# A change to a kernel

A Trainium2 kernel in raw Bass. Each change is traced through the code before it is run; then its result is given, and at the end why.

## The inputs

From the reference program:

~~~python
D_MODEL = 1024
BATCH = 1
SEQ = 256
DEPTH = 2
CHUNK = 64
PE_DIM = 256
EPS = 1e-6
M_HEADS = 4
M_DK = 256
M_DV = 256
M_QK = M_HEADS * M_DK
M_V = M_HEADS * M_DV
CONV_K = 4
R_HEADS = 4
R_DK = 256
R_DV = 512
R_QK = R_HEADS * R_DK
R_V = R_HEADS * R_DV
ROPE_BASE = 10000.0
D_FF = 4 * D_MODEL
IN_SIZES = (M_QK, M_QK, M_V, M_V, M_HEADS, M_HEADS, R_QK, R_QK, R_V, R_V, D_MODEL, D_MODEL)
N_IN = M_QK * 2 + M_V * 2 + M_HEADS * 2 + R_QK * 2 + R_V * 2 + D_MODEL * 2
F_GATE_OFFSET = M_QK * 2 + M_V * 2 + M_HEADS
GLA_HEADS = 4
GLA_VW = D_MODEL // 2
GLA_DV = GLA_VW // GLA_HEADS
GLA_KW = GLA_VW // 2
GLA_DK = GLA_KW // GLA_HEADS
GLA_LORA = 16
GLA_TAU = 16.0
GLA_CHUNK = 64
RWKV_W = D_MODEL - GLA_VW
RWKV_HEAD = 64
RWKV_HEADS = RWKV_W // RWKV_HEAD
RWKV_W_LORA = 32
RWKV_A_LORA = 32
RWKV_G_LORA = 96
RWKV_LNX_EPS = 64e-5
ATT_HEADS = 8
ATT_HEAD = D_MODEL // ATT_HEADS
IDX_HEADS = 8
IDX_DIM = 64
TOPK_MAX = 256
Q_BLOCK = 128
ROPE_THETA = 10000.0
NEG = -1e30
def setup_inputs(seed=0):
    out = dict(first_inputs(seed))
    for name, value in second_inputs(seed + 1).items():
        if name != "x":
            out[name + "_2"] = value
    return out
def setup_inputs(seed=0):
    import zlib
    import numpy as np
    out = dict(_drawn_inputs(seed))
    spreads = {}
    factors = {'conv_b': 5.812,
     'norm3_g': 3.933,
     'gla_a_b_2': 4.439,
     'gla_norm_g_2': 4.668,
     'rwkv_w2_2': 8.0,
     'rwkv_a0_2': 3.334,
     'rwkv_lnx_g_2': 2.856,
     'rwkv_lnx_b_2': 5.013}
    for name, (base, spread) in spreads.items():
        noise = np.random.default_rng([zlib.crc32(name.encode()), seed]).standard_normal(out[name].shape)
        drawn = base * np.exp(spread * noise) if base else spread * noise
        out[name] = __import__('jax').numpy.asarray(drawn.astype(out[name].dtype))
    for name, factor in factors.items():
        out[name] = (out[name] * factor).astype(out[name].dtype)
    return out
~~~

## The kernel

This version passes the check below. Parts that the changes do not touch are left out, as marked.

~~~python
from contextlib import ExitStack
import numpy as np
import concourse.bass as bass
from concourse import mybir
F32 = mybir.dt.float32
F32R = mybir.dt.float32r
U32 = mybir.dt.uint32
ALU = mybir.AluOpType
ACT = mybir.ActivationFunctionType
AXX = mybir.AxisListType.X
P = 128
D = 1024
S = 256
# ... lines 14 to 28 left out
           ("ffb1", 4, 2), ("ffb2", 2, 4), ("peg", 2, 2)]
CHUNK, TILE = {}, {}
_c = _t = 0
for _name, _n, _per in ORDER_A:
    for _i in range(_n):
        CHUNK[_name, _i] = _c
        TILE[_name, _i] = _t
        _c, _t = _c + 1, _t + _per
CHUNKS_A, TILES_A = _c, _t
PER_CHUNK = {_name: _per for _name, _n, _per in ORDER_A}
assert CHUNKS_A % 2 == 0 and TILES_A % RAW == 0
BY_ACT = ("mqk", "rqk", "ffa1", "ffb1")
TAKEN = []
for _name, _n, _ in ORDER_A:
    for _i in range(_n):
        TAKEN.append((_name in BY_ACT, 1 + sum(a == (_name in BY_ACT) for a, _ in TAKEN)))
ROW_OF = {}
ROW_CHUNK = []
for _name, _n, _gains in (("mv", 2, 0), ("mo", 2, 1), ("gm", 2, 0), ("rv", 4, 0), ("rg", 4, 1), ("gr", 2, 0), ("ffb2", 2, 0)):
    for _i in range(_n):
        ROW_OF[_name, _i] = len(ROW_CHUNK)
        ROW_CHUNK += [CHUNK[_name, _i]] * (1 + _gains)
ROWS_A = len(ROW_CHUNK)
GAIN_ROWS = {ROW_OF[_name, _i] + 1: _n + _i + 1 for _name, _n, _of in (("mo", 0, 2), ("rg", 2, 4)) for _i in range(_of)}
RROW = 4
assert ROWS_A % RROW == 0
COL = {}
_c = 0
for _name, _n in (("norm1", 8), ("norm2", 8), ("norm3", 8), ("bmqk", 16), ("brqk", 16), ("convw", 64), ("convb", 16),
                  ("bff1", 32), ("gatew", 64)):
    COL[_name] = _c
    _c += _n
COLS_A = _c
T_H, T_YM, T_YR, T_MG, T_H2, T_H3 = 0, 4, 8, 16, 20, 24
CONST_A = {}
_c = 0
for _name, _n in (("cum", P), ("ones", P), ("mask", P), ("decay", HEADS * 384), ("cos", S), ("sin", S), ("headsel", HEADS * P),
                  ("one", 1)):
    CONST_A[_name] = (_c, _n)
    _c += _n
CONSTS_A = _c
CHUNK_T = 64
LEVELS = 6
CONST_B = {}
_c = 0
for _name, _n in (("same_head", P), ("upto", P), ("strict_upto", 2 * CHUNK_T), ("diag2", 2 * P),
                  ("levels", LEVELS * CHUNK_T), ("eye64", CHUNK_T), ("level0_t", CHUNK_T), ("keep", S), ("half", 2),
                  ("iota", P), ("causal", TT * S), ("cos128", TT * 64), ("sin128", TT * 64),
                  ("ln_eps", 1), ("lnx_eps", 1), ("one", 1)):
    CONST_B[_name] = (_c, _n)
    _c += _n
CONSTS_B = _c
CONST_EVEN = CONST_B["iota"][0]
CONST_LEAD = CONST_B["cos128"][0]
SMALL = 64
LEAD = 496
EVEN, EVEN_OUT, ODD, ODD_OUT = 0, 12, 148, 156
PEER_Q, PEER_UV = (16, 160), (20, 164)
TILES_B = 292
ALPHA = (2 * LAYERS) ** 0.25
LN_EPS, LNX_EPS = 1e-5, 64e-5
GH, GDK, GDV = 4, 64, 128
RH, RN = 8, 64
EW = 512
AH, AD = 8, 128
IH, ID = 8, 64
SELECT = 64
KEYS, PH, PK = 128, 8, 16
JH = KEYS // 2
PAIRS = JH // 2
GT = 4
HOT = 3
GROUPS = S // GT
EXPERT_PAIRS = 2 * PAIRS
HELD = 48
EARLY = EXPERT_PAIRS - HELD
HELD_J = 2 * HELD
LATE_J = KEYS - HELD_J
SETS = 16
SET_GROUPS = GROUPS // SETS
# ... lines 109 to 116 stand in the diff
for _p in range(FIRST_GATED, LAST_GATED + 1):
    _units = (7, UNITS - 1) if _p == FIRST_GATED else (3, 9) if _p == LAST_GATED else (4, 9, UNITS - 1)
    GROUPS_IN[_p] = [(_u, _g + _i) for _i, _u in enumerate(_units)]
    _g += len(_units)
assert _g == GROUPS
PAIRS_BEFORE = {_h: _p + (_u == UNITS - 1) for _p in GROUPS_IN for _u, _h in GROUPS_IN[_p]}
PAIR_OF = {_h: _p for _p in GROUPS_IN for _, _h in GROUPS_IN[_p]}
TOKENS_BEFORE = [GT * sum(PAIRS_BEFORE[_h] <= _p for _h in range(GROUPS)) for _p in range(EXPERT_PAIRS)]
WEIGHED = [_p for _p in range(EXPERT_PAIRS) if TOKENS_BEFORE[_p]]
def mid_groups(p):
    return [g for u, g in GROUPS_IN.get(p, ()) if u < UNITS - 1]
def end_groups(p):
    return [g for u, g in GROUPS_IN.get(p, ()) if u == UNITS - 1]
def hidden_at(p):
    return p if p < HELD else p + EARLY
def output_at(o):
    return HELD + o if o < EARLY else EXPERT_PAIRS + o
def expert_at(q):
    if q < HELD or EXPERT_PAIRS <= q < EXPERT_PAIRS + EARLY:
        n = q if q < HELD else q - EARLY
        return "hidden", n, n if n < PAIRS else n + PAIRS
    n = q - HELD if q < EXPERT_PAIRS else q - EXPERT_PAIRS
    return "output", n, n + PAIRS if n < PAIRS else n + 2 * PAIRS
ECOL = {}
_c = 0
for _name, _n in (("mu_side", 2), ("mu", 12), ("gla_a_b", 2), ("w0", 4), ("a0", 4), ("k_k", 4), ("k_a", 4), ("r_k", 4)):
    ECOL[_name] = _c
    _c += _n
ECOLS = _c
ORDER_B = [("gqk", EVEN, 1, "act"), ("gv", EVEN + 2, 1, "act"), ("gg", EVEN + 4, 1, "act"), ("r", EVEN + 6, 1, "act"),
           ("k", EVEN + 8, 1, "act"), ("v", EVEN + 10, 1, "act"), ("eout", EVEN_OUT, 2, "dve"), ("pq0", PEER_Q[0], 2, "act"),
           ("oqi", ODD, 1, "dve"), ("okv", ODD + 2, 1, "dve"), ("oq", ODD + 4, 2, "dve"), ("oout", ODD_OUT, 2, "dve"),
           ("pq1", PEER_Q[1], 2, "act")]
CHUNK_B, TILE_B, READ_B = {}, {}, []
for _name, _t, _n, _by in ORDER_B:
    for _i in range(_n):
# ... lines 153 to 159 stand in the diff
for _t in range(TILES_B):
    _by = _t in MIX_LO_BY_POOL or any(_t - _first in LO_BY_POOL for _first in PEER_UV)
    _counts[_by] += 1
    LO_COUNT[_t] = (_by, _counts[_by])
LORA = 1024
G2, W2 = (slice(0, 96), slice(0, EW)), (slice(96, 128), slice(0, EW))
GA2, A2 = (slice(0, 32), slice(EW, EW + 256)), (slice(32, 64), slice(EW, 2 * EW))
EROW = {"gla_g": slice(0, GDV), "lnx_g": slice(GDV, GDV + EW), "lnx_b": slice(GDV + EW, GDV + 2 * EW)}
EROWS = GDV + 2 * EW
HALVES = tuple(slice(t * P, (t + 1) * P) for t in range(TT))
FT = EW // P
GP = GH // 2
CH = P // CHUNK_T
A_LAYER = {"conv_done": 8, "decay_ready": 4, "ff_hi": 8, "ff_lo": 8, "floor_ready": 1, "fm_ready": 1, "gate_mm": 5,
           "gated": 14, "gi_ready": 1, "gw_split": 2, "gz_ready": 1, "half_done": 3, "hstd_ready": 2, "lf_ready": 1,
           "lnf_ready": 1, "m_ready": 1, "merged_ready": 2, "mmask_ready": 4, "pe_mm": 1, "read_act": 16, "read_dve": 28,
           "rqk_ready": 4, "ry_read": 4, "score_done": 8, "sq_ready": 8, "stats_ready": 2, "std_ready": 6, "t_hi": 28,
           "t_lo": 28, "tap_ready": 8, "trans_done": 28, "weighed_ready": 8, "xn_ready": 6, "y_done": 8, "y_ready": 6}
def steps(*names):
    return {name: i + 1 for i, name in enumerate(names)}
EVEN_PE = steps("side", "la", "w", "a", "g", "scores", "keys", "kv", "o")
EVEN_ACT = steps("side", "gates", "lnexp", "w", "a", "decays", "keys", "copied", "std")
EVEN_DVE = steps("side", "la", "cumsum", "decayed", "scores", "states", "gla")
CHUNKS = TT * CH
LEVEL_STEPS = [f"{s}{n}" for n in range(LEVELS) for s in "xd"]
RW_PE = steps("bonus", "norm", "nat", "lr", "x0", *LEVEL_STEPS[2:], "z", "y")
RW_ACT = steps("decays", "norm", "nat", "z", "std")
RW_DVE = steps("cumsum", "bonus", "norm", "tilde", "lr", *LEVEL_STEPS, "stats")
ODD_PE = steps("it", "index0", "index1", "qt0", "qt1", "L00", "L10", "qt2", "qt3", "L01", "L11", "T00", "T01", "T10", "T11",
               "O00", "O10", "O01", "O11")
ODD_ACT = steps("it", "index0", "index1", "qt0", "qt1", "qt2", "qt3", "E00", "E01", "E10", "E11", "C00", "C01", "C10", "C11")
ODD_DVE = steps("turned", "kib", "rope", "G00", "G01", "G10", "G11", "N00", "N01", "N10", "N11")
UNITS_BY_HEADS = ((0, 0), (1, 0), (0, 1), (1, 1))
class Order:
    def __init__(self, eng, own):
        self.eng, self.own, self.count = eng, own, {}
    def __call__(self, ins, signal=None):
        s = self.own if signal is None else signal
        self.count[s] = self.count.get(s, 0) + 1
        ins.then_inc(s, 1)
        self.eng.wait_ge(s, self.count[s])
    def also(self, ins):
        self.count[self.own] = self.count.get(self.own, 0) + 1
        ins.then_inc(self.own, 1)
    def done(self, signal):
        self.count[signal] = self.count.get(signal, 0) + 1
        self.eng.sem_inc(signal, 1)
    def settle(self):
        self.eng.wait_ge(self.own, self.count[self.own])
class Common:
    def __init__(self, nc, ctx, weights):
        def sb(name, shape, dt=F32):
            return ctx.enter_context(nc.sbuf_tensor(name, shape, dt))
        def sem(name):
            return ctx.enter_context(nc.semaphore(name))
        self.weights = weights
        self.raw = sb("raw", [P, RAW, TW])
        self.w_hi = sb("w_hi", [P, SPLIT, TW], F32R)
        self.w_lo = sb("w_lo", [P, SPLIT, TW], F32R)
        self.x = sb("x", [P, TT, D])
        self.lead = sb("lead", [P, LEAD])
        self.act_hi = sb("act_hi", [P, KD, S], F32R)
        self.act_lo = sb("act_lo", [P, KD, S], F32R)
        self.ident = self.lead[:, 0:P]
        self.small = self.lead[:, P:P + SMALL]
        self.const_lead = self.lead[:, P + SMALL:P + SMALL + CONSTS_B - CONST_LEAD]
        self.psum = [ctx.enter_context(nc.psum_tensor(f"bank{b}", [P, CW], F32)) for b in range(8)]
        self.raw_loaded = [sem(f"raw_loaded{r}") for r in range(RAW)]
        self.hi_ready = sem("hi_ready")
        self.lo_ready = sem("lo_ready")
        self.tile_used = sem("tile_used")
        self.x_ready = sem("x_ready")
        self.out_stored = sem("out_stored")
def first_block(nc, ctx, m, x_in, rows, cols, bgate, p_t, w_pe, final_row, identity, consts_a):
    raw, w_hi, w_lo, x, act_hi, act_lo, ident, psum = m.raw, m.w_hi, m.w_lo, m.x, m.act_hi, m.act_lo, m.ident, m.psum
    raw_loaded, hi_ready, lo_ready, tile_used, x_ready = m.raw_loaded, m.hi_ready, m.lo_ready, m.tile_used, m.x_ready
    def sb(name, shape, dt=F32, stack=ctx):
        return stack.enter_context(nc.sbuf_tensor(name, shape, dt))
    def sem(name):
        return ctx.enter_context(nc.semaphore(name))
# ... lines 240 to 1122 left out
def second_block(nc, ctx, m, base, erows, ecols, lora_w, side_w, keys, ln_rows, consts_b, spill, out):
    raw, w_hi, w_lo, x, act_hi, act_lo, ident, psum = m.raw, m.w_hi, m.w_lo, m.x, m.act_hi, m.act_lo, m.ident, m.psum
    raw_loaded, hi_ready, lo_ready, tile_used = m.raw_loaded, m.hi_ready, m.lo_ready, m.tile_used
    V, A = nc.vector, nc.scalar
    total = base + TILES_B
    def sb(name, shape, dt=F32, stack=ctx):
        return stack.enter_context(nc.sbuf_tensor(name, shape, dt))
# ... lines 1130 to 1181 left out
    kp = sb("kp", [P, FT, S], F32, rw)
    kt = sb("kt", [P, FT, S], F32, rw)
    cw = sb("cw", [P, FT, S], F32, rw)
    pm = sb("pm", [P, FT, S], F32, rw)
    bt = sb("bt", [P, FT, S], F32, rw)
    ar = sb("ar", [P, FT, 2, S], F32, rw)
    lrb = sb("lrb", [P, TT, 2, FT, 2, CHUNK_T], F32, rw)
    lrk = sb("lrk", [P, TT, 2, FT, 2, CHUNK_T], F32, rw)
    dt_ = sb("dt_", [P, TT, 2, FT, CHUNK_T], F32, rw)
    s_all = sb("s_all", [P, CHUNKS - 1, FT, P], F32, rw)
    gap3 = sb("gap3", [P, TT * EW + FT], F32, rw)
    rnorm = sb("rnorm", [P, TT, RH], F32, rw)
    rstat = sb("rstat", [P, TT, RH, 2], F32, rw)
    rkind = sb("rkind", [P, FT, 2], F32, rw)
    bonus = sb("bonus", [P, TT, RH], F32, rw)
    r6 = sb("r6", [P, RH, 6], F32, rw)
    rw.close()
    even.close()
    def by_half(buf):
        return buf[:, :, :].rearrange("p f s -> p (f s)").rearrange("p (t e f s) -> p t e f s", t=TT, e=2, f=FT)
    def nat_of(buf):
        return buf[:, :, :].rearrange("p f s -> p (f s)").rearrange("p (t n) -> p t n", t=TT)
    sq = sgw
    nat = {"a": nat_of(cw), "b": nat_of(pm), "k": nat_of(pinv), "v": nat_of(sgw)}
    dd, xx = by_half(asig), by_half(kk)
    zz, tat, uu = nat_of(asig), bt, nat_of(kt)
    norm = ymix[:, :, EW:2 * EW]
    fade = [nat_of(buf)[:, t, :].rearrange("p (f s) -> p f s", f=FT) for buf, t in ((kp, 0), (kp, 1), (kk, 0))]
    centred = nat_of(cw)
    odd = ExitStack()
    ln_row_mix = sb("ln_row_mix", [P, 2, D], F32, odd)
    qn = sb("qn", [P, TT, D], F32, odd)
    qin_ = sb("qidx", [P, TT, IH * ID], F32, odd)
    kn = sb("kn", [P, TT, AD], F32, odd)
    vn = sb("vn", [P, TT, AD], F32, odd)
    kid = sb("kid", [P, TT, 2 * ID], F32, odd)
    wi = sb("wi", [P, TT, IH], F32, odd)
    rtmp = sb("rtmp", [P, 2, CW // 2], F32, odd)
    q_t = sb("q_t", [P, AH, S], F32, odd)
    qi_t = sb("qi_t", [P, IH // 2, S], F32, odd)
    k_t = sb("k_t", [P, S], F32, odd)
    kib = sb("kib", [P, 2 * S], F32, odd)
    rel = sb("rel", [P, TT, IH, S], F32, odd)
    score = sb("score", [P, TT, S], F32, odd)
    madd = sb("madd", [P, TT, S], F32, odd)
    logit = sb("logit", [P, AH, S], F32, odd)
    pt = sb("pt", [P, AH, TT, P], F32, odd)
    amax = sb("amax", [P, TT, AH], F32, odd)
    asum = sb("asum", [P, TT, AH], F32, odd)
    top8 = sb("top8", [P, 8], F32, odd)
    logit_at, pt0 = (rel[:, 0, :, 0:P], logit), rel[:, 0, :, P:S]
    odd.close()
    peer = ExitStack()
    hid = sb("hid", [P, HELD_J, S], F32, peer)
    pairs_of = lambda n, count: hid[:, 2 * n:2 * n + 2 * count, :]
    ss = tuple(pairs_of(32 + 4 * t, 4).rearrange("p j s -> p (j s)").rearrange("p (c n) -> p c n", n=KEYS) for t in range(TT))
    pq, keys_sb = pairs_of(40, 4), pairs_of(44, 4)
    hot = pq.rearrange("p h s -> p (h s)").rearrange("p (h k a) -> p h k a", h=PH, k=PK)
    late = pairs_of(0, EARLY).rearrange("p j s -> p (j s)").rearrange("p (s j t) -> p s j t", s=SETS, j=LATE_J)
    ijg = sb("ijg", [P, 3, S], F32, peer)
    gating = ExitStack()
    hot_i = sb("hot_i", [P, HOT, GT, KEYS], F32, gating)
    hot_j = sb("hot_j", [P, HOT, GT, KEYS], F32, gating)
    staged = sb("staged", [P, 2, LATE_J, SET_T], F32, gating)
    gating.close()
    choosing = ExitStack()
    tops = sb("tops", [P, 2 * PH, PK], F32, choosing)
    topi = sb("topi", [P, 2 * PH, PK], U32, choosing)
    topf = sb("topf", [P, 2 * PH, PK], F32, choosing)
    best = sb("best", [P, TT, PH, PK], F32, choosing)
    pos = sb("pos", [P, PH, PK], U32, choosing)
    posab = sb("posab", [P, 2, PH * PK], U32, choosing)
    posf = sb("posf", [P, 2, PH * PK], F32, choosing)
    sel = sb("sel", [P, TT, 3, PH * PK], F32, choosing)
    gsum = sb("gsum", [P, TT * PH], F32, choosing)
    choosing.close()
    summing = ExitStack()
    c_hi = sb("c_hi", [P, 2, 2 * S], F32R, summing)
    c_lo = sb("c_lo", [P, 2, 2 * S], F32R, summing)
    ln_row_ffn = sb("ln_row_ffn", [P, 2, D], F32, summing)
    summing.close()
    peer.close()
    triple = ExitStack()
    under = sb("under", [P, (FIRST_GATED - 1) * 2 * S], F32, triple)
    w_hi3 = sb("w_hi3", [P, TW], F32R, triple)
    w_lo3 = sb("w_lo3", [P, TW], F32R, triple)
    triple.close()
    ln_rows_at = (ln_row_mix, ln_row_ffn, ln_row_mix, ln_row_ffn)
    buffer = {}
    before = {}
    holder = {}
    for _k in range(total):
        places = [_k - base - uv for uv in PEER_UV if 0 <= _k - base - uv < TRIPLE]
        buffer[_k] = places[0] % 3 if places else _k % SPLIT
        before[_k] = holder.get(buffer[_k])
        holder[buffer[_k]] = _k
    def hi_of(k):
        return w_hi3[:, :] if buffer[k] == SPLIT else w_hi[:, buffer[k], :]
    def lo_of(k):
        return w_lo3[:, :] if buffer[k] == SPLIT else w_lo[:, buffer[k], :]
    act_own, dve_own = sem("b_act_own"), sem("b_dve_own")
    b_const = sem("b_const")
    side_loaded = sem("side_loaded")
    even_loaded = sem("even_loaded")
    ln_loaded = sem("ln_loaded")
    lo_pool = sem("lo_pool")
    iota_ready = sem("iota_ready")
    keys_loaded = sem("keys_loaded")
    x_ready = m.x_ready
    tr_done = sem("b_tr_done")
    tr_hi = sem("b_tr_hi")
    tr_lo = sem("b_tr_lo")
    half_done = sem("b_half_done")
    side_hi_ready, side_lo_ready = sem("side_hi_ready"), sem("side_lo_ready")
    read_act, read_dve = sem("b_read_act"), sem("b_read_dve")
    shifted_done = sem("shifted_done")
    even_pe, even_act, even_dve = sem("even_pe"), sem("even_act"), sem("even_dve")
    rw_pe, rw_act, rw_dve = sem("rw_pe"), sem("rw_act"), sem("rw_dve")
    rw_out = sem("rw_out")
    chain_pe, chain_dve = sem("chain_pe"), sem("chain_dve")
    odd_pe, odd_act, odd_dve = sem("odd_pe"), sem("odd_act"), sem("odd_dve")
    att_hi, att_lo = sem("att_hi"), sem("att_lo")
    ln_var, ln_std = sem("ln_var"), sem("ln_std")
    s_done, s_read = sem("s_done"), sem("s_read")
    best_ready = sem("best_ready")
    exp_ready = sem("exp_ready")
    sel_ready = sem("sel_ready")
    sel_t, ijg_ready = sem("sel_t"), sem("ijg_ready")
    hot_eq = sem("hot_eq")
    hot_ready = sem("hot_ready")
    gates_done = sem("gates_done")
    gates_read = sem("gates_read")
    applied = sem("applied")
    weighed = sem("weighed")
    spilled = [sem(f"spilled{b}") for b in range(2)]
    reloaded = sem("reloaded")
    gelu_ready = sem("gelu_ready")
    c_hi_ready, c_lo_ready = sem("c_hi_ready"), sem("c_lo_ready")
    out_stored = m.out_stored
    def normed(n, t):
        return TT + TT * n + t + 1
    def wait_read(eng, c):
        by, count = READ_B[c]
        eng.wait_ge(read_act if by == "act" else read_dve, count)
    def wait_lo(eng, k):
        by_pool, count = LO_COUNT[k - base] if k >= base else (False, k + 1)
        eng.wait_ge(lo_pool if by_pool else lo_ready, count)
    block = ctx.enter_context(nc.Block())
    @block.sync
    def _(sp):
        def stream(first, end, source):
            for k in range(first, end):
                wait_lo(sp, k - RAW)
                sp.dma_start(raw[:, k % RAW, :], m.weights[source + k - first]).then_inc(raw_loaded[k % RAW], 16)
        at = base + RAW
        for layer in range(LAYERS):
            first = base + PEER_UV[layer]
            stream(at, first, at)
            for q in range(2 * EXPERT_PAIRS):
                k = first + q
                stream(k, k + 1, first + expert_at(q)[2])
                for s in range(SETS):
                    if q == PAIR_OF[SET_GROUPS * s + SET_GROUPS - 1] + RAW + 1:
                        sp.wait_ge(gates_read, GROUPS * layer + SET_GROUPS * (s + 1))
                        sp.dma_start(spill[s], staged[:, s % 2, :, :].rearrange("p j t -> p (j t)")).then_inc(spilled[s % 2], 16)
                    if q == output_at(s) + RAW:
                        if s == 0:
                            for b in range(2):
                                sp.wait_ge(spilled[b], 16 * (SETS // 2) * (layer + 1))
                        sp.wait_ge(c_lo_ready, EXPERT_PAIRS * layer + s + 1)
                        sp.dma_start(pairs_of(s, 1).rearrange("p j s -> p (j s)"), spill[s]).then_inc(reloaded, 16)
            at = first + 2 * EXPERT_PAIRS
        stream(at, total, at)
        for t in range(TT):
            sp.wait_ge(x_ready, normed(2 * LAYERS - 1, t))
            sp.dma_start(out[:, t, :], x[:, t, :]).then_inc(out_stored, 16)
        sp.wait_ge(out_stored, 16 * TT)
    @block.gpsimd
    def _(pool):
        pool.dma_start(side_raw[:, :, :], side_w).then_inc(side_loaded, 16)
        pool.dma_start(const_even[:, :], consts_b[:, 0:CONST_EVEN]).then_inc(b_const, 16)
        pool.dma_start(const_rest[:, :], consts_b[:, CONST_EVEN:CONST_LEAD]).then_inc(b_const, 16)
        pool.dma_start(const_lead, consts_b[:, CONST_LEAD:CONSTS_B]).then_inc(b_const, 16)
        pool.dma_start(lora[:, :], lora_w).then_inc(even_loaded, 16)
        pool.dma_start(ecol[:, :], ecols).then_inc(even_loaded, 16)
        pool.dma_start(erow[:, :], erows.partition_broadcast(P)).then_inc(even_loaded, 16)
        def ln_load(n):
            pool.dma_start(ln_rows_at[n][:, 0, :], ln_rows[2 * n].partition_broadcast(P)).then_inc(ln_loaded, 16)
            pool.dma_start(ln_rows_at[n][:, 1, :], ln_rows[2 * n + 1].partition_broadcast(P)).then_inc(ln_loaded, 16)
        def lo(k):
            pool.wait_ge(hi_ready, k + 1)
            nc.gpsimd.tensor_tensor(lo_of(k), raw[:, k % RAW, :], hi_of(k).bitcast(F32), ALU.subtract).then_inc(lo_pool, 1)
        pool.wait_ge(rw_pe, TT * RW_PE["z"])
        for k in MIX_LO_BY_POOL:
            lo(base + k)
        pool.wait_ge(tr_lo, 8)
        ln_load(0)
        pool.dma_start(keys_sb, keys[0]).then_inc(keys_loaded, 16)
        def peer_layer(layer):
            first, g0 = base + PEER_UV[layer], GROUPS * layer
            def weigh(g):
                pool.wait_ge(hot_eq, g0 + g + 1)
                at = hot_j[:, g % HOT, :, :]
                nc.gpsimd.tensor_tensor(at, at, ijg[:, 2, g * GT:(g + 1) * GT].unsqueeze(2).broadcast_to([P, GT, KEYS]), ALU.mult).then_inc(hot_ready, 1)
            for q in range(FIRST_GATED):
                if q in LO_BY_POOL:
                    lo(first + q)
            for g in range(HOT):
                weigh(g)
            for p in range(FIRST_GATED, LAST_GATED + 1):
                for g in mid_groups(p):
                    if g + HOT < GROUPS:
                        weigh(g + HOT)
                if p + 2 in LO_BY_POOL:
                    lo(first + p + 2)
                for g in end_groups(p):
                    if g + HOT < GROUPS:
                        weigh(g + HOT)
            pool.wait_ge(gates_done, GROUPS * (layer + 1))
            for b in range(2):
                pool.wait_ge(spilled[b], 16 * (SETS // 2) * (layer + 1))
            ln_load(2 * layer + 1)
        peer_layer(0)
        pool.wait_ge(x_ready, normed(1, TT - 1))
        ln_load(2)
        pool.wait_ge(att_lo, 2 * TT)
        pool.dma_start(keys_sb, keys[1]).then_inc(keys_loaded, 16)
        peer_layer(1)
    @block.tensor
    def _(pe):
        mm = nc.tensor.matmul
        def halves_of(ki, split):
            if split is not None and ki % 2 == 0:
                pe.wait_ge(tr_lo, split + ki // 2 + 1)
        wide_ident = ident.unsqueeze(1).broadcast_to([P, CW // P, P])
        def warm(bank, n):
            for _ in range(n):
                mm(psum[bank][:, :], ident, wide_ident, start=True, stop=True)
        def natural(name, i, tiles=(0, 1), split=None, half=None):
            c, k0 = CHUNK_B[name, i], base + TILE_B[name, i]
            if c >= 2:
                wait_read(pe, c - 2)
            for j in tiles:
                k = k0 + j
                pe.wait_ge(hi_ready, k + 1)
                apart = half is not None and j == 1
                for group in [(t,) for t in range(TT)] if apart else [tuple(range(TT))]:
                    for kk_ in range(KB):
# ... lines 1430 to 1672 left out
        def peer_layer(layer, split):
# ... lines 1674 to 1742 left out
            for p in range(HELD):
                hidden(p)
                if p == SELECTED:
# ... lines 1746 to 1753 left out
            for p in range(HELD, EXPERT_PAIRS):
# ... lines 1755 to 1838 left out
    def _(act):
# ... lines 1840 to 1961 left out
        def peer_layer(layer, t0):
# ... lines 1963 to 1987 left out
            def stage(g):
# ... lines 1989 to 1993 left out
                if n == 0 and s > 1:
                    act.wait_ge(spilled[s % 2], 16 * (SETS // 2 * layer + s // 2))
                A.activation(staged[:, s % 2, :, n * GT:(n + 1) * GT], src[:, HELD_J:KEYS, :], ACT.Copy).then_inc(gates_read, 1)
            def upper(o):
# ... lines 1998 to 2002 left out
                if o in (WEIGHED[0], HELD):
                    act.wait_ge(weighed, w0 + WEIGHED.index(HELD - 1 if o < HELD else EXPERT_PAIRS - 1) + 1)
                if o < HELD:
                    A.activation(c_hi[:, o % 2, :].rearrange("p (j s) -> p j s", j=2), pairs_of(o, 1), ACT.Copy).then_inc(c_hi_ready, 1)
                else:
                    n = 2 * (o - HELD)
                    A.activation(c_hi[:, o % 2, :].rearrange("p (j s t) -> p s j t", j=2, s=SETS), late[:, :, n:n + 2, :], ACT.Copy).then_inc(c_hi_ready, 1)
            split_hi(tile + 2)
            for q in range(2 * EXPERT_PAIRS):
                kind, n, _ = expert_at(q)
                if kind == "hidden":
                    for g in mid_groups(n):
                        stage(g)
                    if n == LAST_GATED:
# ... lines 2017 to 2028 left out
                if q == SELECTED - 2:
                    act.wait_ge(best_ready, layer + 1)
                    do(A.activation(best[:, :, :, :], best[:, :, :, :], ACT.Exp), exp_ready)
                if q == SELECTED:
# ... lines 2033 to 2084 left out
    def _(dve):
# ... lines 2086 to 2342 left out
        def peer_layer(layer, t0):
# ... lines 2344 to 2407 left out
            def weigh(p):
                dve.wait_ge(gelu_ready, p0 + p + 1)
                if p < HELD:
                    n = TOKENS_BEFORE[p]
                    at, src = pairs_of(p, 1)[:, :, 0:n], psum[4 + p % 2][:, :].rearrange("p (j s) -> p j s", j=2)[:, :, 0:n]
                else:
                    if p == HELD:
                        dve.wait_ge(reloaded, 16 * SETS * (layer + 1))
                    n = 2 * (p - HELD)
                    at, src = late[:, :, n:n + 2, :], psum[4 + p % 2][:, :].rearrange("p (j s t) -> p s j t", j=2, s=SETS)
                V.tensor_tensor(at, src, at, ALU.mult).then_inc(weighed, 1)
            def lower(o):
                dve.wait_ge(c_hi_ready, p0 + o + 1)
                if o < HELD:
                    halves = lambda ap: ap.rearrange("p (j s) -> p j s", j=2)
                    src = pairs_of(o, 1)
                else:
                    halves = lambda ap: ap.rearrange("p (j s t) -> p s j t", j=2, s=SETS)
                    n = 2 * (o - HELD)
# ... lines 2427 to 2436 left out
            split_lo(tile + FIRST_GATED)
# ... lines 2438 to 2440 left out
            for q in range(FIRST_GATED - 1, 2 * EXPERT_PAIRS):
                kind, n, _ = expert_at(q)
                if kind == "hidden":
                    for g in mid_groups(n):
                        apply(g)
                    if n == LAST_GATED:
                        lower(0)
                        lower(1)
                if q + 2 not in LO_BY_POOL and q < 2 * EXPERT_PAIRS - 1:
# ... lines 2450 to 2586 left out
def program(nc, x_in, weights, rows, cols, bgate, p_t, w_pe, final_row, identity, consts_a, erows, ecols, lora_w, side_w, keys, ln_rows,
            consts_b, out):
    ctx = ExitStack()
    with ctx:
        m = Common(nc, ctx, weights)
        spill = nc.dram_tensor("spill", (SETS, P, LATE_J * SET_T), F32, kind="Internal").ap()
# ... lines 2593 to 2732 left out
~~~

## The check

Each version is built for the chip and then run in the instruction-level simulator with its race detector on. The run must end, and the outputs must be finite and agree with the reference within bounds. A version can fail by a data race, a semaphore race, a deadlock, NaN or inf, wrong values, a read of memory that it has not written, or a refusal by the build. The simulator fills memory that was never written with NaN and refuses most reads of bytes that still belong to an earlier tile. The race detector takes semaphore waits and drains, with what follows from them, as order. Queue order serves between TensorE's matmuls and transposes, except in the row-tile case below; on another engine it does not order a compute instruction's write after an earlier compute instruction's read, whatever the distance. It also counts as data races, when nothing orders them, two engines on one PSUM bank and 32-partition quadrant, reads included; two matmuls from different row tiles of one tiling mode into one bank and quadrant; and two Pool instructions in which different Q7 cores both read or both write the same 16 partitions, the cores being counted from each operand's start partition. A wait on an engine's compute instruction covers its earlier compute instructions. Most reads of SBUF or PSUM bytes last written under another tensor's name are refused, padding included.

## Change 1, to the kernel above

~~~diff
--- before.py
+++ after.py
@@ -109,8 +109,8 @@
 SET_T = SET_GROUPS * GT
 GATE_BANKS = (6, 7, 1, 2, 3)
 TRIPLE = 21
-FIRST_GATED, LAST_GATED = 25, 46
-SELECTED = 23
+FIRST_GATED, LAST_GATED = 26, 47
+SELECTED = FIRST_GATED - 2
 UNITS = 2 * KD
 GROUPS_IN = {}
 _g = 0
@@ -153,7 +153,7 @@
         CHUNK_B[_name, _i] = len(READ_B)
         TILE_B[_name, _i] = _t + 2 * _i
         READ_B.append((_by, 1 + sum(b == _by for b, _ in READ_B)))
-LO_BY_POOL = set(range(2, 25)) | set(range(27, HELD, 2))
+LO_BY_POOL = set(range(2, FIRST_GATED)) | set(range(FIRST_GATED + 2, HELD, 2))
 MIX_LO_BY_POOL = (EVEN_OUT, EVEN_OUT + 1)
 LO_COUNT = {}
 _counts = {True: 0, False: LAYERS * TILES_A}
~~~

### Trace

1. Hunks. Hunk 1: FIRST_GATED 25→26, LAST_GATED 46→47, SELECTED 23→24. This moves GROUPS_IN, PAIR_OF, PAIRS_BEFORE, TOKENS_BEFORE, WEIGHED, the size of `under` (so the offsets of `w_hi3`, `w_lo3`), and the `q` at which sync stores `staged` to `spill`. Hunk 2: LO_BY_POOL becomes 2..25 plus 28, 30, ..., 46, which changes LO_COUNT and the split of work between `lo_pool` and `lo_ready`.

2. Group count. Pair 26 gets units 7 and 15, pair 47 gets 3 and 9, and pairs 27..46 get three each: 2 + 20·3 + 2 = 64. `assert _g == GROUPS` holds with 256/4 = 64. Groups 0 and 1 lie in pair 26; groups 62 and 63 lie in pair 47.

3. Is each low half made once? Pool's first loop, `for q in range(FIRST_GATED)`, takes 2..25. Its gated loop takes `p + 2` for p = 26..47, so 28, 30, ..., 46; 48 and 49 are not in the set. On the vector engine, `split_lo(tile + FIRST_GATED)` names 26. The loop then starts at q = 25 and its printed test selects q + 2 = 27, 29, ..., 47, then every later tile. No tile from 2 up is doubled or missed, and LO_COUNT is built from the same set.

4. Do the weighing tokens still fit before HELD = 48? The first group has unit 7 in pair 26, so PAIRS_BEFORE = 26 and WEIGHED[0] = 26. Group 61 is the end unit of pair 46, giving 47. Groups 62 and 63 use units 3 and 9 of pair 47, also giving 47. TOKENS_BEFORE[47] = 256, so pair 47 is weighed whole, and late pairs begin at 48. The bound is met exactly.

5. The sync queue. With EXPERT_PAIRS = 64 and EARLY = 16, `output_at(s)` is 48 + s for s = 0..15. The store test is `q == PAIR_OF[SET_GROUPS * s + SET_GROUPS - 1] + RAW + 1`. SET_GROUPS is 4.
   - s = 0: group 3 is in pair 27, so the store is at q = 28 + RAW.
   - s = 7: group 31 is in pair 36 (groups 29..31), so q = 37 + RAW.
   - s = 14: group 59 is in pair 46 (59..61), so q = 47 + RAW.
   - s = 15: group 63 is in pair 47, so q = 48 + RAW.

6. Where is the first reload? `if q == output_at(s) + RAW` with s = 0 gives q = 48 + RAW, the same trip as the store of set 15. Both tests stand inside `for s in range(SETS)`, which starts at s = 0. At s = 0 the store test is false, while the reload test is true and runs `sp.wait_ge(spilled[b], 16 * (SETS // 2) * (layer + 1))` for b = 0 and 1. In layer 0 both waits need 128.

7. Values at that wait: `spilled[0]` gets sets 0, 2, ..., 14, eight stores, so it can reach 128. `spilled[1]` has only sets 1, 3, ..., 13, seven stores, so at most 112. The eighth is set 15's `sp.dma_start(spill[s], staged...)`, which the same instruction stream emits at s = 15, behind the wait. The printed increments of `spilled` all come from this one line.
   With the old value 46 the last store was at 47 + RAW, one trip earlier, so the wait could be met whatever RAW is. Now sync stops. Weight loads stop behind it, and Pool's own later wait on `spilled[1]` is never met.

8. Moved triple buffer. `under` grows from 24·512·4 = 49152 to 25·512·4 = 51200 bytes. A chunk of 1024 × 512 weights fills two tiles, so TW = 2048 and each of `w_hi3` and `w_lo3` takes 8192 bytes. They end at 67584 instead of 65536. `triple` and `peer` open at the same stack place, and `ss[0]` is `pairs_of(32, 4)`, starting at 32·2048 = 65536. The last 2048 bytes of `w_lo3` now lie on the first four score rows of `ss[0]`.
   Pool writes `w_lo3` for tiles 2, 5, ..., 20 after only `pool.wait_ge(hi_ready, k + 1)`. The lines that write and read `ss` are left out, so whether a wait orders them cannot be shown here. This is a real overlap and a possible race or stale read earlier in the layer.

9. Scalar staging. Set s waits on `spilled[s % 2]` ≥ 16·(s // 2) in layer 0. For s = 15 that is 112, from sets up to 13, which sync issues before it stops. Staging adds no second cycle.

10. Weighing. The stall at q = 48 + RAW of layer 0 follows from printed lines on every schedule: sync waits for a store that only sync would issue later. The `w_lo3` overlap with `ss[0]` could surface sooner as a race or a refused read, but its accesses are unseen. The forecast is a deadlock, with a data race as the runner-up.

Verdict before the run: it deadlocks (chance of passing: 2 in 100).

### Result

The version failed with a data race.

~~~text
RaceCondition: Single-core race (core 0)
WRITE(w_lo3) without proper synchronization with prior op READ(hid) which is DVE instruction #1248, but this WRITE is only synchronized with DVE instructions through #1237.
Prior Instruction I-28963 : DVE MaxIndex wait:S[b_dve_own]>=210 out=[dt.uint32@topi_set+8:[[256, 128], [1, 8]]] in=[dt.float32@tops_set+8:[[256, 128], [1, 8]], dt.float32@hid_set+16384:[[24576, 128], [1, 128]]]  update:S[b_dve_own]++1
Current Instruction I-12326 :  PL TensorTensor wait:S[hi_ready]>=223 out=[dt.float32r@w_lo3_set:[[2048, 128], [1, 2048]]] in=[dt.float32@raw_set+4096:[[8192, 128], [1, 2048]], dt.float32@w_hi3_set:[[2048, 128], [1, 2048]]] op=AluOpType.subtract  update:S[lo_pool]++1
~~~

## Trying a fix

Step 8 found this: the Pool subtract writes `w_lo3` over `ss[0]`, the `hid_set+16384` that MaxIndex reads. The grown `under` is the fault. Step 7's separate fault is mended too: the store of set 15 must precede the `spilled` waits, so the loops are split.

~~~diff
--- before.py
+++ after.py
@@ -1263,5 +1263,5 @@
     peer.close()
     triple = ExitStack()
-    under = sb("under", [P, (FIRST_GATED - 1) * 2 * S], F32, triple)
+    under = sb("under", [P, SELECTED * 2 * S], F32, triple)
     w_hi3 = sb("w_hi3", [P, TW], F32R, triple)
     w_lo3 = sb("w_lo3", [P, TW], F32R, triple)
@@ -1345,4 +1345,5 @@
                         sp.wait_ge(gates_read, GROUPS * layer + SET_GROUPS * (s + 1))
                         sp.dma_start(spill[s], staged[:, s % 2, :, :].rearrange("p j t -> p (j t)")).then_inc(spilled[s % 2], 16)
+                for s in range(SETS):
                     if q == output_at(s) + RAW:
                         if s == 0:
~~~

With SELECTED at 24, `under` is 49152 bytes again and `w_lo3` ends at 65536, just below `ss[0]`. The third buffer serves tiles only up to 20, so pair 24 comes later. At q = 48 + RAW the store of set 15 now precedes both waits for 128. The left-out lines remain the risk: pair 47 leaves no hidden pair between the last gates and the first output, and SELECTED has changed parity, which may disturb a bank's order. Chance of passing: 58 in 100.

The patched version passed the check.

The pass confirms that the two hunks together meet the check; the patched version was not run on a chip. No run tested either hunk alone, so the deadlock's cure rests on the recount, not on a failed run. Both are cures: the first takes `w_lo3` off the bytes of `ss[0]`, the second only reorders sync's own stream and adds no wait. Nothing of the change is given up, and 26, 47 and 24 stand. The forecast's fears about left-out lines did not come true in this run.

## Why change 1 failed

The rule that decides the race is the check's: a write that no wait orders after an earlier read of the same bytes on another engine is a race. `lo(k)` has only the wait on `hi_ready` in front of its write. In the kernel before the change, 25 - 1 gave 24 pairs under the third buffer, so its end met the start of `ss[0]` and no order was needed.

The second fault has its own rule: a wait cannot be met by an increment that the same instruction stream issues only behind it. The old value 46 protected these lines by putting the last store one trip before the first reload.

A chip would be exposed to the race too: the Trainium skill's architecture page says engines run in parallel and meet only through semaphores, so the search could read weights and choose wrong indices (not run).

The trace in hindsight. Step 8 reached the overlap, with the right bytes, but closed on "whether a wait orders them cannot be shown here", and step 10 ranked it below the stall. The printed lines allowed more weight on it: `lo` waits on `hi_ready` alone, and scalar waits on `best_ready` as late as `q == SELECTED - 2`, which is 22. That is a sign, not a proof, that the vector engine's choosing may still run during tiles 2 to 20. Those tiles also precede trip 48 + RAW, so the race, if real, would be met first.

The deadlock of steps 6 and 7 recounts correctly, but the first run stopped before it, so it was never seen in a run. The patched version does not have it: the second `for s in range(SETS):` lets set 15's store be issued before the reload wait. The counts of steps 2 to 5 hold.

To carry over. When a schedule constant also sizes a filler that places overlaid buffers, recompute where the last buffer ends against every live view there, and, where bytes are shared, ask which wait, directly or through what follows from it, orders the buffer's accesses against the view's. Of two faults found, compare the loop trips at which each is met.
